# A change to a kernel

A Trainium2 kernel in raw Bass. Each change is traced through the code before it is run; then its result is given, and at the end why.

## The inputs

From the reference program:

~~~python
D_MODEL = 1024
BATCH = 1
SEQ = 256
DEPTH = 2
DEC_BATCH = 8
DEC_SEQ = 4
PAST_LEN = 256
PAGE_SIZE = 128
N_HEADS = 8
HEAD_DIM = D_MODEL // N_HEADS
IDX_HEADS = 8
IDX_DIM = 64
IDX_TOPK = 256
IDX_QBLOCK = 64
ATTN_SCALE = HEAD_DIM ** -0.5
ATTN_SPLITS = (N_HEADS * HEAD_DIM,
               2 * N_HEADS * HEAD_DIM,
               3 * N_HEADS * HEAD_DIM,
               3 * N_HEADS * HEAD_DIM + IDX_HEADS * IDX_DIM,
               3 * N_HEADS * HEAD_DIM + IDX_HEADS * IDX_DIM + IDX_DIM)
ATTN_IN = 3 * N_HEADS * HEAD_DIM + IDX_HEADS * IDX_DIM + IDX_DIM + IDX_HEADS
GM_CHUNK = 128
GM_WIDTH = D_MODEL
GM_GROUPS = 8
GM_GROUP_DIM = GM_WIDTH // GM_GROUPS
D_FF = 2816
N_EXPERTS = 8
TOP_K_EXPERTS = 2
D_FF_EXPERT = 3584
N_ATTN_LAYERS = (DEPTH + 1) // 2
N_GMLP_LAYERS = DEPTH // 2
EPS = 1e-6
NEG = -1e30
kernel_name = 'dsa_gmlp_hybrid_step'
~~~

The reference program's inputs, by name, type and shape:

~~~text
x_prompt: float32 [1, 256, 1024]
x_sample: float32 [8, 4, 1024]
cache_k: float32 [1, 20, 128, 8, 128]
cache_v: float32 [1, 20, 128, 8, 128]
cache_kidx: float32 [1, 20, 128, 64]
page_table: int32 [8, 2]
norm_mix: float32 [2, 1024]
norm_ffn: float32 [2, 1024]
attn_w_in: float32 [1, 1024, 3656]
attn_g_q: float32 [1, 128]
attn_g_k: float32 [1, 128]
attn_g_kidx: float32 [1, 64]
attn_w_out: float32 [1, 1024, 1024]
gm_w_in: float32 [1, 1024, 2048]
gm_ln_g: float32 [1, 1024]
gm_ln_b: float32 [1, 1024]
gm_w_s: float32 [1, 8, 128, 128]
gm_b_s: float32 [1, 8, 128]
gm_w_out: float32 [1, 1024, 1024]
ffn_w_gate: float32 [1, 1024, 2816]
ffn_w_up: float32 [1, 1024, 2816]
ffn_w_down: float32 [1, 2816, 1024]
moe_w_router: float32 [1, 1024, 8]
moe_w_gate: float32 [1, 8, 1024, 3584]
moe_w_up: float32 [1, 8, 1024, 3584]
moe_w_down: float32 [1, 8, 3584, 1024]
~~~

## The kernel

This version passes the check below. Parts that the changes do not touch are left out, as marked.

~~~python
import itertools
from contextlib import ExitStack
import concourse.bass as bass
from concourse import mybir
from concourse.alu_op_type import AluOpType as ALU
F32 = mybir.dt.float32
F32R = mybir.dt.float32r
I32 = mybir.dt.int32
ACT = mybir.ActivationFunctionType
AX = mybir.AxisListType
P = 128
D = 1024
KD = D // P
NP = 256
NSEQ, TS = 8, 4
NS = NSEQ * TS
T = NP + NS
ROWS = [P, P, NS]
H, HD = 8, 128
IH, ID = 8, 64
PAST = 256
PAGES = PAST // P
WS = PAST + TS
# ... lines 24 to 32 left out
NEG = -1e30
MARK = -3e38
MARKED = -2e38
SCALE = HD ** -0.5
MAXBLK = (T + P - 1) // P
# ... lines 38 to 43 stand in the diff
WD = 3
OW = 3
GATE, UP, DOWN = range(3)
HALF = SLOT // 2
BODY = []
# ... lines 49 to 61 left out
    def add(self, name, consumer):
        self.index[name] = len(self.order)
        self.order.append(consumer)
    def ap(self, name):
        return self.banks[self.index[name] % len(self.banks)]
    def full(self, name):
        return self.full_sem, self.index[name] + 1
    def freed(self, name):
        n = self.index[name]
        who = self.order[n]
        return self.freed_sem[who], self.order[:n + 1].count(who)
    def free_sem(self, name):
        return self.freed_sem[self.order[self.index[name]]]
    def room(self, engine, name):
        n = self.index[name] - len(self.banks)
        if n >= 0:
            who = self.order[n]
            engine.wait_ge(self.freed_sem[who], self.order[:n + 1].count(who))
def build(nc, a, out):
    ctx = ExitStack()
    def sem(name):
        return ctx.enter_context(nc.semaphore(name))
    def sb(name, shape, dt=F32, stack=None):
        return (stack or ctx).enter_context(nc.sbuf_tensor(name, shape, dt))
    def both(name, shape, stack=None):
        with ExitStack() as under:
            bits12 = sb(name + "_r", shape, F32R, stack=under)
        return sb(name, shape, stack=stack), bits12
    rings = [both(f"ring{i}", [P, SLOT]) for i in range(RING - 1)]
    idx = ExitStack()
    qiz = sb("qiz", [P, IH, T], stack=idx)
    qix = sb("qix", [P, NSEQ, IH, TS], stack=idx)
    kisq = sb("kisq", [P, T], stack=idx)
    rls = sb("rls", [P, 2, WS], stack=idx)
    selm4 = sb("selm4", [P, 2, NS, IH], stack=idx)
    idx.close()
    assert IH * T + NSEQ * NS + T + 2 * WS + 2 * NS * IH <= SLOT
# ... lines 99 to 105 stand in the diff
    upper = sb("upper", [P, P])
    iota = sb("iota", [P, P])
    epst = sb("epst", [P, 1])
    sum4 = sb("sum4", [P, NS])
    trunk = ExitStack()
# ... lines 111 to 117 left out
    early = ExitStack()
    hE, hE_r = both("hE", [P, KD, T], early)
    SEL0 = NS - 2 * TS
    under = ExitStack()
# ... lines 122 to 132 left out
    selw = sb("selw", [P, 2, NS], stack=early)
    kiT = sb("kiT", [P, T], stack=early)
    kitok = sb("kitok", [P, 3, ID], stack=early)
    sc0 = sb("sc0", [P, P], stack=early)
    sc1 = sb("sc1", [P, NP], stack=early)
    scs = sb("scs", [NS, WS], stack=early)
# ... lines 139 to 143 left out
    rl = big[:].rearrange("p (g c) -> p g c", g=6)
# ... lines 145 to 155 left out
    under = ExitStack()
# ... lines 157 to 160 left out
    sq2 = sb("sq2", [P, 2, T], stack=early)
    rt2 = sb("rt2", [P, 2, T], stack=early)
    qkv = ExitStack()
    wde = sb("wde", [P, WRING, 1024], F32R, stack=qkv)
    qkv.close()
    KT = sb("KT", [P, 2, H, P], stack=early)
    sm = sb("sm", [P, 2, CH], stack=early)
    st = sb("st", [P, 4, 8], stack=early)
    PT = sb("PT", [P, 2, CH], stack=early)
# ... lines 170 to 175 stand in the diff
    kip = sb("kip", [P, NSEQ * PAGES, 2, ID], stack=early)
    early.close()
    dense = ExitStack()
    wd = sb("wd", [P, WD, 1024], F32R, stack=dense)
    hL, hL_r = both("hL", [P, KD, T], dense)
    ffn = ExitStack()
# ... lines 182 to 189 left out
    gm = ExitStack()
# ... lines 191 to 266 left out
    a_full, a_act, a_dve = sem("a_full"), sem("a_act"), sem("a_dve")
    b_full, b_act, b_dve = sem("b_full"), sem("b_act"), sem("b_dve")
    A = Bank(banks[0:6], a_full, {"act": a_act, "dve": a_dve})
    B = Bank(banks[6:8], b_full, {"act": b_act, "dve": b_dve})
    w_in = [sem(f"w_in{i}") for i in range(RING)]
    x_in = [sem(f"x_in{i}") for i in range(3)]
    par_in, pt_in, kip_in, gm_in, wr_in, ws_in = (sem(n) for n in
        ("par_in", "pt_in", "kip_in", "gm_in", "wr_in", "ws_in"))
    const, zeros, chain, achain, pchain = (sem(n) for n in ("const", "zeros", "chain", "achain", "pchain"))
    sq_act, sq_dve, root, h_ready = (sem(n) for n in ("sq_act", "sq_dve", "root", "h_ready"))
# ... lines 277 to 282 stand in the diff
    v_head, v_tail, v_used, o_used = (sem(n) for n in ("v_head", "v_tail", "v_used", "o_used"))
    pair_ok, stat_zero, stat_head = (sem(n) for n in ("pair_ok", "stat_zero", "stat_head"))
    qz_ok = sem("qz_ok")
    stored, kv_stored = sem("stored"), sem("kv_stored")
    ln_ok, lnroot, ws_ok, wsS_ok = (sem(n) for n in ("ln_ok", "lnroot", "ws_ok", "wsS_ok"))
    mk_ok, mix_ok, ln_bad = (sem(n) for n in ("mk_ok", "mix_ok", "ln_bad"))
    moe_zero, neg_m1, ex_ok, sel_ok, items_ok = (sem(n) for n in ("moe_zero", "neg_m1", "ex_ok", "sel_ok", "items_ok"))
    d_head, d_tail, p_tail, d_used = (sem(n) for n in ("d_head", "d_tail", "p_tail", "d_used"))
    h_head, h_tail, hh_head, hh_tail = (sem(n) for n in ("h_head", "h_tail", "hh_head", "hh_tail"))
    q_head, q_tail, q_used = sem("q_head"), sem("q_tail"), sem("q_used")
    usq_ok, usum_ok, r_ok, rk_ok, silu_ok, prod_ok, gelu_ok = (sem(n) for n in
        ("usq_ok", "usum_ok", "r_ok", "rk_ok", "silu_ok", "prod_ok", "gelu_ok"))
    o_head, o_tail, wo_head, wo_tail, wo_used = (sem(n) for n in
        ("o_head", "o_tail", "wo_head", "wo_tail", "wo_used"))
    late_ok, cnt_ok, dup_ok, many = sem("late_ok"), sem("cnt_ok"), sem("dup_ok"), sem("many")
    second_hi = sem("second_hi")
    y_half = sem("y_half")
    hs_ok, gvo_ok, bs_ok = sem("hs_ok"), sem("gvo_ok"), sem("bs_ok")
    ss_zero, ss_ok, ssum_ok, rroot, uT_ok, wrg_ok = (sem(n) for n in
        ("ss_zero", "ss_ok", "ssum_ok", "rroot", "uT_ok", "wrg_ok"))
    t_full, pg_full, ga_full, sc_full = (sem(n) for n in ("t_full", "pg_full", "ga_full", "sc_full"))
    comb_ok, table_set, table_in, from_in, to_in, y_out = (sem(n) for n in
        ("comb_ok", "table_set", "table_in", "from_in", "to_in", "y_out"))
    x_set, z_set, xg_in, z_in, xtok_in = (sem(n) for n in ("x_set", "z_set", "xg_in", "z_in", "xtok_in"))
    end_stored = sem("end_stored")
    gathers, scatters, looks = sem("gathers"), sem("scatters"), sem("looks")
    heTh_ok, xgh_ok, hoh_ok, yh_ok = (sem(n) for n in ("heTh_ok", "xgh_ok", "hoh_ok", "yh_ok"))
    sg_ok, he_ok, heT_ok, xg_ok, pickT_ok, y_ok, pick_ok, sc_ok = (sem(n) for n in
        ("sg_ok", "he_ok", "heT_ok", "xg_ok", "pickT_ok", "y_ok", "pick_ok", "sc_ok"))
    SCORES = {3 + g: g for g in range(6)}
# ... lines 313 to 322 left out
    B.add("ki", "dve")
    B.add("kissq", "act")
    for q in range(4):
        A.add(("kipt", q), "act")
# ... lines 327 to 347 stand in the diff
    for m in range(3):
        for half in range(2):
            A.add(("kt", m, half), ("act", "dve")[half])
    for g in range(2):
# ... lines 352 to 435 left out
        last = min(4 * i + 3, NFB - 1)
# ... lines 437 to 452 left out
    for n, (name, _) in enumerate(stream):
# ... lines 454 to 462 left out
    F0 = len(quarters)
# ... lines 464 to 474 left out
    for n, (tile, _, _) in enumerate(quarters):
        first_of.setdefault(tile, n)
    VQ0 = first_of["v", 0]
    FD0, GU0, GV0, GU4, GO0 = (first_of[t] for t in (("fd", 0, 0), ("gu", 0), ("gv", 0), ("gu", 1), ("go", 0)))
    def in_tile(n, ring=ring):
        tile, kind, q = quarters[n]
        if kind == "rows":
# ... lines 482 to 488 left out
    def its_tails_ready(n):
        return (p_tail, n + 1) if n < F0 else (d_tail, n - F0 + 1)
    def its_heads(n):
        buf = wde[:, n % WRING, :] if n < F0 else wd[:, (n - F0) % WD, :]
# ... lines 493 to 498 stand in the diff
        place = KT[:].rearrange("p a h s -> p (a h s)") if b % 2 == 0 else \
            hE[:].rearrange("p k t -> p (k t)")[:, 0:PAGES * H * P]
        return place.rearrange("p (h g s) -> p h g s", h=H, g=PAGES)
    def of_pair(g, pg, e, part, bank=None):
        if bank is not None:
# ... lines 504 to 553 left out
    def _(sp):
        sp.dma_start(pt_i[0:1, :], a["page_table"].rearrange("(o b) n -> o (b n)", o=1)).then_inc(pt_in, 16)
        for m in range(1, 3):
            src = x_prompt[P * m:P * m + P, :] if m < 2 else x_sample
            sp.dma_start(xin[0:ROWS[m], m, :], src).then_inc(x_in[m], 16)
        for n, (name, _) in enumerate(stream):
            if held_before(n) is not None:
                sp.wait_ge(*stream[held_before(n)][1])
            if n == 1:
                sp.wait_ge(par_in, 16 * 8)
            if n == 3:
                sp.wait_ge(pt_in, 16)
                for j in range(NSEQ * PAGES):
                    pg = sp.value_load(pt_i[0:1, j:j + 1], min_val=0, max_val=n_pool - 1)
# ... lines 568 to 576 stand in the diff
                        sp.wait_ge(*A.freed((group, 2, half)))
                    for m in range(3):
                        sp.dma_start(rows_of(pair, m), rows[0:ROWS[m], m, :]).then_inc(kv_stored, 16)
            s, got = stream_slot(n), w_in[stream_slot(n)]
            if name == "qi":
                sp.dma_start(tile_cols(s, CH), cols(w_att, QI0, CH)).then_inc(got, 16)
            elif name == "kiwi":
                t = tile_cols(s, SMALLW)
                sp.dma_start(t[:, :, 0:ID], cols(w_att, KI0, ID)).then_inc(got, 16)
                sp.dma_start(t[:, :, ID:2 * ID], cols(w_att, KI0, ID)).then_inc(got, 16)
                sp.dma_start(t[:, :, 2 * ID:SMALLW], cols(w_att, WI0, IH)).then_inc(got, 16)
            elif name[0] in ("q", "k", "v"):
                c0 = {"q": Q0, "k": K0, "v": V0}[name[0]] + CH * name[1]
                sp.dma_start(tile_cols(s, CH), cols(w_att, c0, CH)).then_inc(got, 16)
            elif name[0] in ("kp", "vp"):
                for j in range(2 * PAGES):
                    pg = sp.value_load(pt_i[0:1, 4 * name[1] + j:4 * name[1] + j + 1], min_val=0, max_val=n_pool - 1)
                    src = cache[name[0]][bass.ds(pg, 1), :, :].rearrange("o s c -> (o s) c")
                    sp.dma_start(ring[s][:, D * j:D * j + D], src).then_inc(got, 16)
            elif name[0] == "wo":
                sp.dma_start(tile_cols(s, CH), cols(w_o, CH * name[1], CH)).then_inc(got, 16)
            elif name[0] in ("fg", "fu"):
                w = w_fg if name[0] == "fg" else w_fu
                width = min(CH, DFF - CH * name[1])
                sp.dma_start(tile_cols(s, width), cols(w, CH * name[1], width)).then_inc(got, 16)
            elif name[0] == "fd":
                _, half, part = name
# ... lines 604 to 607 left out
            elif name[0] in ("gv", "gu"):
                c0 = (D if name[0] == "gv" else 0) + CH * name[1]
                sp.dma_start(tile_cols(s, CH), cols(w_gi, c0, CH)).then_inc(got, 16)
            elif name[0] == "go":
                sp.dma_start(tile_cols(s, CH), cols(w_go, CH * name[1], CH)).then_inc(got, 16)
        def expert_tile(e, g, kind, c):
            s, got = expert_slot(g), w_in[expert_slot(g)]
            if kind != DOWN:
                w = a["moe_w_gate" if kind == GATE else "moe_w_up"][0]
                src = w[bass.ds(e, 1), :, CH * c:CH * c + CH].rearrange("o (k p) f -> p (o k) f", p=P)
                sp.dma_start(tile_cols(s, CH), src).then_inc(got, 16)
# ... lines 619 to 623 left out
        for g, (kind, c) in enumerate(PRO + BODY):
            if g < RING:
                sp.wait_ge(*stream[N0 + g - RING][1])
            else:
                sp.wait_ge(q_tail, U0 + 2 * (g - RING + 1))
            expert_tile(c // NCH, g, kind, c % NCH)
        sp.wait_ge(items_ok, 1)
        last_item = sp.value_load(cnt_i[0:1, 0:1], min_val=E - 1, max_val=ITEMS - 1)
        def expert_body(i, tiles):
            for t, (kind, c) in enumerate(tiles):
                g = len(PRO) + t
                sp.wait_ge(q_tail, i * HI + (U0 + 2 * (g - RING + 1)))
# ... lines 636 to 639 left out
        sp.wait_ge(sc_ok, 5)
        sp.dma_start(o_y[1][:, 0:CH], xtok[0:NS, 2, 0:CH]).then_inc(end_stored, 16)
        sp.wait_ge(end_stored, 16)
    @block.gpsimd
    def _(pool):
# ... lines 645 to 653 left out
        def select(t, op, fill, base, pattern, cm):
            return nc.gpsimd.affine_select(out=t, in_=t, compare_op=op, fill=fill, base=base, pattern=pattern,
                                           channel_multiplier=cm)
        memsets((ident[:], 0.0), (ones[:], 1.0), (epst[:], EPS))
        select(ident[:], ALU.not_equal, 1.0, 0, [[-1, P]], 1).then_inc(const, 1)
# ... lines 659 to 663 left out
        select(rep8[:].rearrange("k (j h t) -> k j h t", j=4, h=IH), ALU.not_equal, 1.0, 0,
               [[0, 4], [-1, IH], [0, TS]], 1)
        for g in range(2):
            select(selm4[:, g, :, :].rearrange("p (b t) h -> p b t h", t=TS), ALU.not_equal, 1.0, P * g,
                   [[-NS, NSEQ], [-1, TS], [-TS, IH]], 1)
        select(rep32[:].rearrange("k (j q) -> k j q", j=4), ALU.not_equal, 1.0, 0, [[0, 4], [-1, NS]], 1)
        select(rep4[:].rearrange("k (b t) -> k b t", t=TS), ALU.not_equal, 1.0, 0, [[0, NSEQ], [-1, TS]], 1)
        select(bmask[:], ALU.is_ge, 0.0, 0, [[-TS, NSEQ]], 1)
        link(select(vmask3[:], ALU.is_ge, 0.0, 0, [[-1, TS], [-TS, NSEQ]], 1))
        select(bmask[:], ALU.is_ge, 0.0, TS - 1, [[TS, NSEQ]], -1)
        select(vmask3[:], ALU.is_ge, 0.0, TS - 1, [[0, TS], [TS, NSEQ]], -1).then_inc(const, 1)
        pool.wait_ge(kip_in, 16 * NSEQ * PAGES)
        nc.gpsimd.tensor_copy(kip[:, :, 1, :], kip[:, :, 0, :]).then_inc(kip2_ok, 1)
        def tail_of(n):
# ... lines 678 to 691 stand in the diff
        nc.gpsimd.tensor_copy(qz[:, :, 0:TS].rearrange("p (h b) t -> p h b t", h=H),
                              qT[:, :, NP:T].rearrange("p h (b t) -> p h b t", t=TS)).then_inc(qz_ok, 1)
        pool.wait_ge(smask_ok, 2)
        select(sc0[:], ALU.is_ge, NEG, 0, [[-1, P]], 1)
        select(sc1[:], ALU.is_ge, NEG, P, [[-1, NP]], 1).then_inc(masked, 1)
# ... lines 697 to 699 left out
        for part in range(2):
            link(select(pair_pad[:, SEL0:SEL0 + H * NS].rearrange("p (h c) -> p h c", h=H)[:, :, 0:2 * TS]
# ... lines 702 to 708 left out
        select(wsT[:], ALU.is_ge, 0.0, 0, [[0, 8], [1, P]], -1).then_inc(ws_ok, 1)
# ... lines 710 to 719 left out
        last = nc.gpsimd.memset(htok[2 * NS:P, 4, :].bitcast(F32), 0.0)
# ... lines 721 to 752 left out
        for m in range(3):
            pool.dma_start(x_rows[P * m + P:P * m + P + ROWS[m], :], token_rows(m, 0).bitcast(F32)).then_inc(x_set, 16)
# ... lines 755 to 836 left out
    def _(act):
# ... lines 838 to 843 left out
        def copy(dst, src):
            return nc.scalar.activation(dst, src, ACT.Copy)
# ... lines 846 to 850 left out
        def heads_before(stop):
            while split[0] < stop:
# ... lines 853 to 857 left out
                copy(its_heads(n), in_tile(n)).then_inc(d_head, 1)
                split[0] += 1
        def h_heads(ready, seen, src=hL):
            for c in range(KD):
                act.wait_ge(ready, seen + c + 1)
                copy(hT_r[:, c, :], src[:, c, :]).then_inc(h_head, 1)
# ... lines 864 to 869 left out
        act.dma_start(small[34:35, 0:ID], a["attn_g_kidx"]).then_inc(par_in, 16)
        act.dma_start(small[34:35, ID:P], a["attn_g_kidx"]).then_inc(par_in, 16)
# ... lines 872 to 880 left out
        for c in range(KD):
            act.wait_ge(*A.full(("xt", c)))
            copy(xT[:, c, :], A.ap(("xt", c))[:, 0:T]).then_inc(a_act, 1)
# ... lines 884 to 888 left out
        def take_qi(p):
            act.wait_ge(*A.full(("qi", p)))
            bank = A.ap(("qi", p))
            for j in range(2):
                h, r = 2 * p + j, slice(ID * j, ID * j + ID)
                copy(qiz[r, h, :], bank[r, 0:T])
                last = copy(qix[r, :, h, :], bank[r, NP:T].rearrange("p (b t) -> p b t", t=TS))
            last.then_inc(a_act, 1)
        take_qi(0)
        act.wait_ge(*B.full(("ssq", 0)))
        nc.scalar.activation(rt[:], B.ap(("ssq", 0))[:, 0:T], ACT.Sqrt, bias=epst[:, 0:1], scale=1.0 / D)\
          .then_inc(b_act, 1)
# ... lines 901 to 903 left out
        heads_before(WRING)
        act.wait_ge(*B.full("ki"))
        nc.scalar.activation(kisq[:], B.ap("ki")[:, 0:T], ACT.Square).then_inc(kisq_ok, 1)
        for q in range(4):
            act.wait_ge(*A.full(("kipt", q)))
            copy(kipT[:, 4 * q:4 * q + 4, :], A.ap(("kipt", q))[:].rearrange("p (a s) -> p a s", a=4)).then_inc(a_act, 1)
        act.wait_ge(*B.full("kissq"))
# ... lines 911 to 942 stand in the diff
                nc.scalar.activation(rt2[:, j % 2, :], B.ap(("qkn", j))[:, 0:T], ACT.Sqrt, bias=epst[:, 0:1],
# ... lines 944 to 950 stand in the diff
        heads_before(F0)
        for m in range(3):
            act.wait_ge(*A.full(("v", m, 0)))
            copy(tok[0:ROWS[m], m, 0:CH], A.ap(("v", m, 0))[0:ROWS[m], :]).then_inc(a_act, 1)
        for m in range(3):
            act.wait_ge(*A.full(("kt", m, 0)))
            copy(ktok[0:ROWS[m], m, 0:CH], A.ap(("kt", m, 0))[0:ROWS[m], :]).then_inc(a_act, 1)
        def exps(u, rows, nh, w):
            act.wait_ge(neg_ok, u + 1)
            for j in range(nh):
                last = nc.scalar.activation(sm[0:rows, u % 2, w * j:w * j + w], sm[0:rows, u % 2, w * j:w * j + w],
                                            ACT.Exp, bias=st[0:rows, 2 * (u % 2), j:j + 1], scale=SCALE,
                                            accum_out=st[0:rows, 2 * (u % 2) + 1, j:j + 1])
            last.then_inc(exp_ok, 1)
        def take_kt(n):
# ... lines 966 to 968 left out
            copy(keys_of(n // 2)[:, 0:4, n % 2, :], A.ap(("ktr", n, 0))[:].rearrange("p (h s) -> p h s", h=4)).then_inc(a_act, 1)
        def value_head(n):
# ... lines 971 to 973 left out
            copy(value_heads(n), value_page(n)).then_inc(v_head, 1)
        def take_pair(i):
# ... lines 976 to 978 left out
            copy(so_sb[:, i % 2, 0:CH], A.ap(("ov", i, 0))[:]).then_inc(a_act, 1)
        def take_probabilities(u):
# ... lines 981 to 983 left out
            copy(PT[:, u % 2, :], A.ap(("pt", u))[:]).then_inc(a_act, 1)
        def take_unit(u):
# ... lines 986 to 988 left out
            copy(hT[:, mine[0]:mine[0] + nh, P * i:P * i + P],
                 A.ap(("o", u))[:, 0:nh * P].rearrange("p (h t) -> p h t", h=nh)).then_inc(a_act, 1)
# ... lines 991 to 1087 left out
        nc.scalar.activation(rk[0:NS, 2:3], sums[0:NS, T + 2 * E:T + 2 * E + 1], ACT.Sqrt, bias=epst[0:NS, 0:1],
                             scale=1.0 / D)
# ... lines 1090 to 1101 left out
        for half in range(2):
            heads_before(GV0 + QU * half + QU + WD)
            for m in range(3):
# ... lines 1105 to 1107 left out
                nc.scalar.activation(gv[0:r, m, CH * half:CH * half + CH], A.ap(("gv", m, half))[0:r, :], ACT.Gelu,
                                     scale=rk[0:r, m:m + 1]).then_inc(a_act, 1)
# ... lines 1110 to 1158 left out
        for half in range(2):
            if half:
                take_xtok(2, 1)
            for m in range(3):
                act.wait_ge(*A.full(("ho", m, half)))
                r = ROWS[m]
                nc.scalar.activation(token_rows(m, 0)[:, CH * half:CH * half + CH], A.ap(("ho", m, half))[0:r, :], ACT.Copy,
                                     scale=rtok[0:r, m:m + 1]).then_inc(hoh_ok, 1)
# ... lines 1167 to 1179 left out
        for m in range(3):
            nc.scalar.activation(ex[0:ROWS[m], m, :], ex[0:ROWS[m], m, :], ACT.Exp, bias=cden[0:ROWS[m], m, 0:1],
                                 scale=rtok[0:ROWS[m], m:m + 1], accum_out=cden[0:ROWS[m], m, 1:2]).then_inc(ex_ok, 1)
# ... lines 1183 to 1194 left out
        def act_body(i, tiles):
# ... lines 1196 to 1221 left out
            for half in range(2):
# ... lines 1223 to 1229 left out
                else:
                    nc.scalar.activation(ysb[:, part], banks[4 + half][:], ACT.Copy,
                                         scale=slots_to[:, 1:2].bitcast(F32))\
# ... lines 1233 to 1244 left out
    def _(dve):
# ... lines 1246 to 1259 left out
        def h_tail_of(c):
            turned[0] += 1
            dve.wait_ge(h_head, turned[0])
            v.tensor_tensor(hL_r[:, c, :], hL[:, c, :], hT_r[:, c, :].bitcast(F32), ALU.subtract).then_inc(h_tail, 1)
        def raw_tail(n, m, heads):
            turned[0] += 1
            dve.wait_ge(h_head, turned[0])
            v.scalar_tensor_tensor(out=hL_r[:, m, :], in0=xT[:, m, :], scalar=gT[:, 8 * n + m:8 * n + m + 1],
                                   in1=heads[:, m, :].bitcast(F32), op0=ALU.mult, op1=ALU.subtract).then_inc(h_tail, 1)
# ... lines 1269 to 1277 left out
        v.tensor_copy(gT[:], A.ap("par")[:, 0:35]).then_inc(a_dve, 1)
# ... lines 1279 to 1293 left out
        def take_qi(p):
# ... lines 1295 to 1300 left out
            last.then_inc(a_dve, 1)
# ... lines 1302 to 1311 left out
        v.tensor_copy(hs[:], hN[:, :, NP:T]).then_inc(hs_ok, 1)
        dve.wait_ge(*A.full("wi"))
        v.tensor_scalar(wi[:], A.ap("wi")[:, 0:2 * IH].rearrange("p (m h) -> p m h", m=2), IH ** -0.5, None, ALU.mult)
        v.tensor_scalar(wiT[:], A.ap("wi")[0:IH, 64:64 + NS], IH ** -0.5, None, ALU.mult).then_inc(a_dve, 1)
        dve.wait_ge(*B.full("ki"))
        for c in range(KD):
            dve.wait_ge(h_head, c + 1)
            v.tensor_tensor(hE_r[:, c, :], hN[:, c, :], hT_r[:, c, :].bitcast(F32), ALU.subtract).then_inc(h_tail, 1)
        dve.wait_ge(*B.freed("kissq"))
        link(v.reciprocal(rt[:], rt[:]))
        v.scalar_tensor_tensor(out=kiT[:], in0=B.ap("ki")[:, 0:T], scalar=gT[:, 34:35], in1=rt[:],
                               op0=ALU.mult, op1=ALU.mult).then_inc(b_dve, 1)
        dve.wait_ge(*A.freed("wi"))
        dve.wait_ge(*A.full("wrep"))
# ... lines 1326 to 1334 stand in the diff
            for i, scx in ((0, sc0), (1, sc1)):
                w = P * (i + 1)
                per = CH // w
# ... lines 1338 to 1344 stand in the diff
                    else:
                        ins = v.scalar_tensor_tensor(out=scx[:], in0=src, scalar=wi[:, i, h:h + 1], in1=scx[:],
                                                     op0=ALU.mult, op1=ALU.add)
                    if h == IH - 1:
                        ins.then_inc(score_ok, 1)
                        dve.wait_ge(score_ok, i + 1)
# ... lines 1351 to 1354 left out
        def rounds():
            for r in range(TOPK_S // 8 + 1):
                last = r == TOPK_S // 8
                link(v.max(m8[0:NS, :], scs[:]))
# ... lines 1359 to 1362 left out
            dve.wait_ge(masked, 1)
# ... lines 1364 to 1368 left out
            v.tensor_scalar(sc0[:], sc0[:], MARKED, NEG, ALU.is_gt, ALU.mult).then_inc(smask_ok, 1)
            v.tensor_scalar(sc1[:], sc1[:], MARKED, NEG, ALU.is_gt, ALU.mult).then_inc(smask_ok, 1)
            link(v.tensor_scalar(scs[:], scs[:], MARKED, NEG, ALU.is_gt, ALU.mult))
            link(v.tensor_tensor(scs[:, PAST:WS], scs[:, PAST:WS], madd_t[:], ALU.min))
            v.tensor_copy(madd_s[:, 0:PAST], scs[:, 0:PAST])
            link(v.tensor_scalar(scs[:, PAST:WS], scs[:, PAST:WS], NEG, None, ALU.subtract))
            own = madd_s[:, PAST:PAST + NS].rearrange("p (b t) -> p b t", t=TS)
            link(v.tensor_tensor(own, scs[:, PAST:WS].unsqueeze(1).broadcast_to([NS, NSEQ, TS]),
                                 bmask[:].unsqueeze(2).broadcast_to([NS, NSEQ, TS]), ALU.mult))
            v.tensor_scalar(madd_s[:, PAST:PAST + NS], madd_s[:, PAST:PAST + NS], NEG, None, ALU.add).then_inc(mk_ok, 1)
            yield
        choosing = itertools.chain(scores(), rounds())
        for n in range(16):
            dve.wait_ge(*B.freed(("qkn", n)))
            link(v.reciprocal(rt2[:, n % 2, :], rt2[:, n % 2, :]))
            dst, g = (qT, 32) if n < 8 else (kT, 33)
            v.scalar_tensor_tensor(out=dst[:, n % 8, :], in0=A.ap(("qk", n))[:, 0:T], scalar=gT[:, g:g + 1],
                                   in1=rt2[:, n % 2, :], op0=ALU.mult, op1=ALU.mult).then_inc(a_dve, 1)
            if n == 3:
                take_sample_scores()
            if n == V_AT:
                dve.wait_ge(*A.full(("vs", 1)))
                v.tensor_copy(tok[:, 2, CH:D], A.ap(("vs", 1))[:]).then_inc(a_dve, 1)
            for _ in range(0 if n < 4 else 1 if n < 9 else 2):
                next(choosing, None)
        for _ in choosing:
            pass
        for name, dst in (("v", tok), ("kt", ktok)):
            for m in range(3):
                r = ROWS[m]
                dve.wait_ge(*A.full((name, m, 1)))
                v.tensor_copy(dst[0:r, m, CH:D], A.ap((name, m, 1))[0:r, :]).then_inc(a_dve, 1)
        def softmax_in(u, rows, nh, w, bank, mask, freed=a_dve):
            half = sm[0:rows, u % 2, 0:nh * w].rearrange("p (h w) -> p h w", h=nh)
            if u >= 2:
                dve.wait_ge(*A.full(("pt", u - 2) if u - 2 < NU else ("spt", u - 2 - NU)))
            v.tensor_tensor(half, bank[0:rows, 0:nh * w].rearrange("p (h w) -> p h w", h=nh),
                            mask.unsqueeze(1).broadcast_to([rows, nh, w]), ALU.add).then_inc(freed, 1)
            return half
        def softmax_max(u, rows, nh, half, ready):
            dve.wait_ge(*ready)
            link(v.tensor_reduce(st[0:rows, 2 * (u % 2), 4:4 + nh], half, AX.X, ALU.max))
            v.tensor_scalar(st[0:rows, 2 * (u % 2), 0:nh], st[0:rows, 2 * (u % 2), 4:4 + nh], -SCALE, None, ALU.mult)\
# ... lines 1412 to 1417 left out
        def take_kt(n):
# ... lines 1419 to 1421 left out
            v.tensor_copy(keys_of(n // 2)[:, 4:8, n % 2, :], A.ap(("ktr", n, 1))[:].rearrange("p (h s) -> p h s", h=4))\
             .then_inc(a_dve, 1)
# ... lines 1424 to 1427 left out
        def take_pair(i):
# ... lines 1429 to 1431 left out
            v.tensor_copy(so_sb[:, i % 2, CH:D], A.ap(("ov", i, 1))[:]).then_inc(a_dve, 1)
        dve.wait_ge(masked, 2)
        for b in range(NSEQ):
            if b == NU:
                dve.wait_ge(*A.full("mrep"))
                v.tensor_copy(maddr[:], A.ap("mrep")[:, 0:PAST + NS]).then_inc(a_dve, 1)
# ... lines 1438 to 1577 left out
        for _ in norming:
# ... lines 1579 to 1756 left out
    def _(pe):
        mm = nc.tensor.matmul
        tr = nc.tensor.transpose
# ... lines 1760 to 1807 left out
        def project_tokens_split(name, half, n0, tails, seen=None):
# ... lines 1809 to 1827 left out
            mm(A.ap((name, 2, half))[0:NS, :], sum4[:], sums[:, 2, CH * half:CH * half + CH], start=True, stop=True)\
                .then_inc(a_full, 1)
        start_counters(pe, q_used)
        pe.wait_ge(const, 1)
        for _ in range(15):
            mm(B.ap(("ssq", 0))[:, 0:P], ones[:], ident[:], start=True, stop=True)
        pe.wait_ge(par_in, 16 * 8)
        tr(A.ap("par")[:, 0:35], small[:], ident[0:35, 0:35]).then_inc(a_full, 1)
        for m in range(3):
            pe.wait_ge(x_in[m], 16)
        for c in range(KD):
# ... lines 1839 to 1842 left out
            last.then_inc(a_full, 1)
# ... lines 1844 to 1851 left out
        for p in range(2):
            project(("qi", p), w3("qi"), P * p, (hg_ready, 1) if p == 0 else None, hE)
            if p == 1:
                B.room(pe, ("ssq", 0))
                pe.wait_ge(sq_dve, 1)
                mm(B.ap(("ssq", 0))[:, 0:T], ones[:], hT[:, 0, :], start=True, stop=True).then_inc(b_full, 1)
        weights("kiwi")
        A.room(pe, "wi")
        for p in range(2, 4):
# ... lines 1861 to 1865 left out
            last.then_inc(a_full, 1)
# ... lines 1867 to 1870 left out
        last.then_inc(a_full, 1)
        read.then_inc(b_full, 1)
        pe.wait_ge(kip2_ok, 1)
        for q in range(4):
            A.room(pe, ("kipt", q))
            for j in range(4):
                last = tr(A.ap(("kipt", q))[:, P * j:P * j + P],
                          kip[:, 4 * q + j, :, :].rearrange("p a d -> p (a d)"), ident[:])
            last.then_inc(a_full, 1)
# ... lines 1880 to 1882 left out
        mm(A.ap("wrep")[:, 0:NS], rep8[:], wiT[:], start=True, stop=True).then_inc(a_full, 1)
        B.room(pe, "kissq")
        pe.wait_ge(kieps_ok, 1)
        mm(B.ap("kissq")[:, 0:T], ident[:], kieps[:], start=True, stop=False)
        pe.wait_ge(kisq_ok, 1)
# ... lines 1888 to 1930 stand in the diff
                    A.room(pe, ("vs", half))
                    weights(("v", half))
                    for c in range(KD):
                        rows = slice(NS * (c % 4), NS * (c % 4) + NS)
                        last = mm(A.ap(("vs", half))[rows, :], hs[:, c, :], w3(("v", half))[:, c, :],
                                  start=(c < 4), stop=(c >= 4), skip_group_check=True)
# ... lines 1937 to 1950 stand in the diff
            for half in range(2):
                to_tokens(("kt", m, half), kT, m, half, A.freed(("qk", 15)))
        pe.wait_ge(*A.freed(("v", 2, 0)))
        pe.wait_ge(*A.freed(("v", 2, 1)))
        def keys_turn(n):
            weights(("kp", n // 4))
            page = ring[slot[("kp", n // 4)]][:, D * (n % 4):D * (n % 4) + D]
            for q in range(2):
                A.room(pe, ("ktr", n, q))
                for j in range(4):
                    h = 4 * q + j
                    last = tr(A.ap(("ktr", n, q))[:, P * j:P * j + P], page[:, P * h:P * h + P], ident[:])
                last.then_inc(a_full, 1)
        def keys_dot(b):
# ... lines 1965 to 1969 left out
            for h in range(H):
                g, rows, q0 = h // 4, slice(NS * (h % 4), NS * (h % 4) + NS), NS * (NSEQ * h + b) - TS * b
# ... lines 1972 to 1975 left out
                if b == NSEQ - 1 and h % 4 == 3:
                    last.then_inc(b_full, 1)
            if b < NSEQ - 1:
                last.then_inc(kt_free, 1)
        def turn_probabilities(u):
# ... lines 1981 to 1984 left out
            last.then_inc(a_full, 1)
        def values_of_unit(u):
# ... lines 1987 to 1994 left out
            last.then_inc(a_full, 1)
# ... lines 1996 to 1998 left out
        for h in range(H):
            rows = slice(NS * (h % 4), NS * (h % 4) + NS)
            mm(B.ap(("ss", h // 4))[rows, PAST:PAST + NS], qT[:, h, NP:T], kT[:, h, NP:T], start=True, stop=False,
               skip_group_check=True)
        for b in range(NSEQ):
            if b == NU:
                A.room(pe, "mrep")
                pe.wait_ge(mk_ok, 1)
                mm(A.ap("mrep")[:, 0:PAST + NS], rep32[:], madd_s[:], start=True, stop=True).then_inc(a_full, 1)
# ... lines 2008 to 2058 left out
        def heads_of_pair(i):
            final = i == NSEQ // 2 - 1
            for h in range(H):
                if h % 4 == 0:
                    pe.wait_ge(*A.freed(("ov", i, h // 4)))
                rows, c0 = slice(NS * (h % 4), NS * (h % 4) + NS), SEL0 + NS * h - 2 * TS * i
# ... lines 2065 to 2069 left out
        for h in range(H):
            rows = slice(NS * (h % 4), NS * (h % 4) + NS)
# ... lines 2072 to 2131 left out
        for half in range(2):
            A.room(pe, ("gvs", half))
            weights(("gv", half))
            for c in range(KD):
                rows = slice(NS * (c % 4), NS * (c % 4) + NS)
# ... lines 2137 to 2171 left out
        def router(chunks):
            for c in chunks:
                pe.wait_ge(*A.freed(("go", c)))
            for c in chunks:
                rows = slice(NS * (c % 4), NS * (c % 4) + NS)
# ... lines 2177 to 2227 left out
        def gather_columns(half, bank):
            for m, low in ((0, 0), (0, 1), (1, 0), (1, 1), (2, 0)):
# ... lines 2230 to 2233 left out
                rows = token_rows(m, low) if m < 2 else htok[:, 4, :]
# ... lines 2235 to 2372 left out
~~~

## The check

Each version is built for the chip and then run in the instruction-level simulator with its race detector on. The run must end, and the outputs must be finite and agree with the reference within bounds. A version can fail by a data race, a semaphore race, a deadlock, NaN or inf, wrong values, a read of memory that it has not written, or a refusal by the build. The simulator fills memory that was never written with NaN and refuses most reads of bytes that still belong to an earlier tile.

## Change 1, to the kernel above

~~~diff
--- before.py
+++ after.py
@@ -38,6 +38,8 @@
 ITEMS = E * MAXBLK
 FAR = 1000.0
 V_AT = 11
+SQ = 3
+LAG = 2
 QU = 4
 WRING = 4
 NV = 5
@@ -99,7 +101,8 @@
     rings += [both(f"ring{RING - 1}", [P, SLOT])]
     ring, ring_r = zip(*rings)
     ident = sb("ident", [P, P])
-    ones = sb("ones", [P, P])
+    ones_r = sb("ones", [P, P], F32R)
+    ones = ones_r[:].bitcast(F32)
     under = ExitStack()
     hs = sb("hs", [P, KD, NS], stack=under)
     under.close()
@@ -170,6 +173,8 @@
     pt_i = sb("pt_i", [1, NSEQ * PAGES], I32, stack=early)
     under = ExitStack()
     tok = sb("tok", [P, 3, D], stack=under)
+    with ExitStack() as norms:
+        sqs = sb("sqs", [P, 2 * SQ, T], F32R, stack=norms)
     qz = sb("qz", [P, H * NSEQ, NS], stack=under)
     under.close()
     kipT = sb("kipT", [P, NSEQ * PAGES, P], stack=early)
@@ -277,6 +282,7 @@
     par_ok, kisq_ok, kiroot, kiT_ok, kip2_ok, kieps_ok = (sem(n) for n in ("par_ok", "kisq_ok", "kiroot", "kiT_ok", "kip2_ok", "kieps_ok"))
     hg_ready = sem("hg_ready")
     score_ok, masked, smask_ok, selw_ok = (sem(n) for n in ("score_ok", "masked", "smask_ok", "selw_ok"))
+    sqh_ok, sql_ok = sem("sqh_ok"), sem("sql_ok")
     qsq, qroot, qk_ok = (sem(n) for n in ("qsq", "qroot", "qk_ok"))
     neg_ok, exp_ok, p_ok = (sem(n) for n in ("neg_ok", "exp_ok", "p_ok"))
     kt_free, part_used, own_ok = sem("kt_free"), sem("part_used"), sem("own_ok")
@@ -327,21 +333,22 @@
     A.add("wrep", "dve")
     for n in range(16):
         A.add(("qk", n), "dve")
-        if n:
-            B.add(("qkn", n - 1), "act")
+        if n >= LAG:
+            B.add(("qkn", n - LAG), "act")
         if n == 1:
-            A.add("kio", "act")
-            A.add(("iss", 0), "act")
+            B.add("kio", "act")
+            B.add(("iss", 0), "act")
         elif n == 2:
-            A.add(("iss", 1), "act")
+            B.add(("iss", 1), "act")
         elif n == 3:
-            A.add("isel", "dve")
+            B.add("isel", "dve")
         if n in SCORES:
-            A.add(("is", SCORES[n]), "act")
+            B.add(("is", SCORES[n]), "act")
         elif n == V_AT:
             A.add(("vs", 0), "act")
             A.add(("vs", 1), "dve")
-    B.add(("qkn", 15), "act")
+    for n in range(16 - LAG, 16):
+        B.add(("qkn", n), "act")
     for half in range(2):
         for m in range(3):
             A.add(("v", m, half), ("act", "dve")[half])
@@ -493,6 +500,10 @@
         return buf.rearrange("p (c f) -> p c f", c=2 if quarters[n][1] == "rows" else KD)
     def value_page(n, ring=ring):
         return ring[slot["vp", n // 4]][:, D * (n % 4):D * (n % 4) + D]
+    def square_head(n):
+        return sqs[:, n % SQ, :]
+    def square_tail(n):
+        return sqs[:, SQ + n % SQ, :]
     def value_heads(n):
         return vh[:, (2, 0, 1, 3, 4)[n % NV], :]
     def keys_of(b):
@@ -568,9 +579,9 @@
                     sp.dma_start(kip[:, j, 0, :], a["cache_kidx"][0][bass.ds(pg, 1), :, :].rearrange("o s d -> (o s) d"))\
                       .then_inc(kip_in, 16)
             if n == RING + 1:
-                sp.wait_ge(*A.full(("is", 5)))
+                sp.wait_ge(*B.full(("is", 5)))
                 sp.wait_ge(*A.freed("wrep"))
-                sp.wait_ge(*A.freed("isel"))
+                sp.wait_ge(*B.freed("isel"))
             if name == ("vp", 3):
                 for group, pair, rows in (("v", o_v, tok), ("kt", o_k, ktok)):
                     for half in range(2):
@@ -678,14 +689,26 @@
             pool.wait_ge(d_head, n + 1)
             nc.gpsimd.tensor_tensor(in_tile(n, ring_r), in_tile(n), its_heads(n).bitcast(F32), ALU.subtract)\
               .then_inc(p_tail, 1)
-        for n in range(VQ0):
+        def low_square(n):
+            if n >= SQ:
+                pool.wait_ge(*B.full(("qkn", n - SQ)))
+            pool.wait_ge(sqh_ok, n + 1)
+            nc.gpsimd.tensor_tensor(square_tail(n), sq2[:, n % 2, :], square_head(n).bitcast(F32), ALU.subtract)\
+              .then_inc(sql_ok, 1)
+        for n in range(WRING):
             tail_of(n)
-        pool.wait_ge(score_ok, 2)
-        select(sc0[:], ALU.is_ge, NEG, 0, [[-1, P]], 1)
-        select(sc1[:], ALU.is_ge, NEG, P, [[-1, NP]], 1).then_inc(masked, 1)
-        pool.wait_ge(*A.full(("vs", 1)))
-        for n in range(VQ0, F0):
+        for n in range(16):
+            low_square(n)
+            if n == VQ0 - WRING:
+                pool.wait_ge(*A.full(("vs", 1)))
+            tail_of(n + WRING)
+            if n == 12:
+                pool.wait_ge(score_ok, 2)
+                select(sc0[:], ALU.is_ge, NEG, 0, [[-1, P]], 1)
+                select(sc1[:], ALU.is_ge, NEG, P, [[-1, NP]], 1).then_inc(masked, 1)
+        for n in range(VQ0 + WRING, F0):
             tail_of(n)
+        pool.wait_ge(*B.full(("qkn", 15)))
         pool.wait_ge(*A.freed(("kipt", 3)))
         memsets((qz[:], 0.0))
         pool.wait_ge(*A.freed(("qk", H - 1)))
@@ -911,32 +934,36 @@
         nc.scalar.activation(rt[:], B.ap("kissq")[:, 0:T], ACT.Sqrt, scale=1.0 / P).then_inc(b_act, 1)
         def take_indexer(n):
             if n == 1:
-                act.wait_ge(*A.full("kio"))
-                kio = A.ap("kio")[:, 0:3 * P].rearrange("p (m d) -> p m d", m=3)
+                act.wait_ge(*B.full("kio"))
+                kio = B.ap("kio")[:, 0:3 * P].rearrange("p (m d) -> p m d", m=3)
                 copy(kitok[:, 0:2, :], kio[:, 0:2, 0:ID])
-                copy(kitok[0:NS, 2, :], kio[0:NS, 2, 0:ID]).then_inc(a_act, 1)
+                copy(kitok[0:NS, 2, :], kio[0:NS, 2, 0:ID]).then_inc(b_act, 1)
             if n in (1, 2):
                 g = n - 1
-                act.wait_ge(*A.full(("iss", g)))
-                nc.scalar.activation(rls[:, g, :], A.ap(("iss", g))[:, 0:WS], ACT.Relu, scale=ID ** -0.5)\
-                  .then_inc(a_act, 1)
+                act.wait_ge(*B.full(("iss", g)))
+                nc.scalar.activation(rls[:, g, :], B.ap(("iss", g))[:, 0:WS], ACT.Relu, scale=ID ** -0.5)\
+                  .then_inc(b_act, 1)
             elif n in SCORES:
                 g = SCORES[n]
                 act.wait_ge(h_tail, KD)
-                act.wait_ge(*A.full(("is", g)))
-                nc.scalar.activation(rl[:, g, :], A.ap(("is", g))[:], ACT.Relu, scale=ID ** -0.5).then_inc(a_act, 1)
+                act.wait_ge(*B.full(("is", g)))
+                nc.scalar.activation(rl[:, g, :], B.ap(("is", g))[:], ACT.Relu, scale=ID ** -0.5).then_inc(b_act, 1)
             elif n == V_AT:
                 act.wait_ge(*A.full(("vs", 0)))
                 copy(tok[:, 2, 0:CH], A.ap(("vs", 0))[:]).then_inc(a_act, 1)
-        for n in range(17):
+        for n in range(16 + LAG):
             if n < 16:
                 act.wait_ge(*A.full(("qk", n)))
                 if n >= 2:
-                    act.wait_ge(*B.full(("qkn", n - 2)))
+                    act.wait_ge(sql_ok, n - 1)
                 nc.scalar.activation(sq2[:, n % 2, :], A.ap(("qk", n))[:, 0:T], ACT.Square).then_inc(qsq, 1)
+                if n >= SQ:
+                    act.wait_ge(*B.full(("qkn", n - SQ)))
+                act.wait_ge(qsq, n + 1)
+                copy(square_head(n), sq2[:, n % 2, :]).then_inc(sqh_ok, 1)
                 heads_before(n + 1 + WRING)
-            if n >= 1:
-                j = n - 1
+            if n >= LAG:
+                j = n - LAG
                 act.wait_ge(*B.full(("qkn", j)))
                 if j >= 2:
                     act.wait_ge(*A.freed(("qk", j - 2)))
@@ -944,7 +971,7 @@
                                      scale=1.0 / HD).then_inc(b_act, 1)
             take_indexer(n)
             if n == 9:
-                act.wait_ge(*A.freed("kio"))
+                act.wait_ge(*B.freed("kio"))
                 for m in range(3):
                     store(rows_of(o_ki, m), kitok[0:ROWS[m], m, :])
         nc.scalar.activation(rt[0:1, 0:1], epst[0:1, 0:1], ACT.Exp)
@@ -1326,9 +1353,9 @@
         v.tensor_tensor(selw[:, 0, :], selm[:, 0, :], A.ap("wrep")[:, 0:NS], ALU.mult)
         v.tensor_tensor(selw[:, 1, :], selm[:, 1, :], A.ap("wrep")[:, 0:NS], ALU.mult).then_inc(a_dve, 1)
         def take_sample_scores():
-            dve.wait_ge(*A.full("isel"))
-            v.tensor_copy(scs[:], A.ap("isel")[0:NS, 0:WS]).then_inc(a_dve, 1)
-            dve.wait_ge(*A.freed("isel"))
+            dve.wait_ge(*B.full("isel"))
+            v.tensor_copy(scs[:], B.ap("isel")[0:NS, 0:WS]).then_inc(b_dve, 1)
+            dve.wait_ge(*B.freed("isel"))
             link(v.tensor_tensor(scs[:, PAST:WS], scs[:, PAST:WS], vmask[:], ALU.mult))
             link(v.tensor_tensor(scs[:, PAST:WS], scs[:, PAST:WS], madd_t[:], ALU.add))
         def scores():
@@ -1338,7 +1365,7 @@
                 for h in range(IH):
                     g, j = (h // per, h % per) if i == 0 else (2 + h // per, h % per)
                     if j == 0:
-                        dve.wait_ge(*A.freed(("is", g)))
+                        dve.wait_ge(*B.freed(("is", g)))
                     src = rl[:, g, w * j:w * j + w]
                     if h == 0:
                         ins = v.tensor_scalar(scx[:], src, wi[:, i, h:h + 1], None, ALU.mult)
@@ -1888,43 +1915,43 @@
         mm(B.ap("kissq")[:, 0:T], ones[:], kisq[:], start=False, stop=True).then_inc(b_full, 1)
         def indexer(n):
             if n == 1:
-                A.room(pe, "kio")
+                B.room(pe, "kio")
                 pe.wait_ge(*B.freed("ki"))
                 for m in range(3):
-                    last = tr(A.ap("kio")[0:ROWS[m], P * m:P * m + P], kiT[:, P * m:P * m + ROWS[m]], ident[:])
-                last.then_inc(a_full, 1)
+                    last = tr(B.ap("kio")[0:ROWS[m], P * m:P * m + P], kiT[:, P * m:P * m + ROWS[m]], ident[:])
+                last.then_inc(b_full, 1)
                 pe.wait_ge(*A.freed(("qi", 2)))
                 pe.wait_ge(*A.freed(("qi", 3)))
             if n in (1, 2):
                 g = n - 1
-                A.room(pe, ("iss", g))
+                B.room(pe, ("iss", g))
                 for j in range(4):
                     b = 4 * g + j
-                    rows = A.ap(("iss", g))[NS * j:NS * j + NS, :]
+                    rows = B.ap(("iss", g))[NS * j:NS * j + NS, :]
                     q = qix[:, b, :, :].rearrange("p h t -> p (h t)")
                     pe.wait_ge(*A.freed(("kipt", b // 2)))
                     mm(rows[:, 0:PAST], q, kipT[:, 2 * b:2 * b + 2, :].rearrange("p a s -> p (a s)"),
                        start=True, stop=True)
                     last = mm(rows[:, PAST:WS], q, kiT[:, NP + TS * b:NP + TS * b + TS], start=True, stop=True)
-                last.then_inc(a_full, 1)
+                last.then_inc(b_full, 1)
             if n == 3:
-                A.room(pe, "isel")
+                B.room(pe, "isel")
                 pe.wait_ge(*A.freed("wrep"))
                 for g in range(2):
-                    pe.wait_ge(*A.freed(("iss", g)))
-                    last = mm(A.ap("isel")[0:NS, 0:WS], selw[:, g, :], rls[:, g, :], start=(g == 0), stop=(g == 1))
-                last.then_inc(a_full, 1)
+                    pe.wait_ge(*B.freed(("iss", g)))
+                    last = mm(B.ap("isel")[0:NS, 0:WS], selw[:, g, :], rls[:, g, :], start=(g == 0), stop=(g == 1))
+                last.then_inc(b_full, 1)
             if n in SCORES:
                 g = SCORES[n]
-                A.room(pe, ("is", g))
+                B.room(pe, ("is", g))
                 i = 0 if g < 2 else 1
                 w = P * (i + 1)
                 per = CH // w
                 for j in range(per):
                     h = (g if i == 0 else g - 2) * per + j
-                    last = mm(A.ap(("is", g))[:, w * j:w * j + w], qiz[:, h, P * i:P * i + P], kiT[:, 0:w],
+                    last = mm(B.ap(("is", g))[:, w * j:w * j + w], qiz[:, h, P * i:P * i + P], kiT[:, 0:w],
                               start=True, stop=True)
-                last.then_inc(a_full, 1)
+                last.then_inc(b_full, 1)
             if n == V_AT:
                 pe.wait_ge(hs_ok, 1)
                 for half in range(2):
@@ -1937,14 +1964,17 @@
                     last.then_inc(a_full, 1)
         def head_ssq(n):
             B.room(pe, ("qkn", n))
-            pe.wait_ge(qsq, n + 1)
-            mm(B.ap(("qkn", n))[:, 0:T], ones[:], sq2[:, n % 2, :], start=True, stop=True).then_inc(b_full, 1)
+            pe.wait_ge(sqh_ok, n + 1)
+            mm(B.ap(("qkn", n))[:, 0:T], ones_r[:], square_head(n), start=True, stop=False)
+            pe.wait_ge(sql_ok, n + 1)
+            mm(B.ap(("qkn", n))[:, 0:T], ones_r[:], square_tail(n), start=False, stop=True).then_inc(b_full, 1)
         for n in range(16):
             project_split(("qk", n), n, hE_r, 1 if n == 0 else None)
-            if n:
-                head_ssq(n - 1)
+            if n >= LAG:
+                head_ssq(n - LAG)
             indexer(n)
-        head_ssq(15)
+        for n in range(16 - LAG, 16):
+            head_ssq(n)
         for half in range(2):
             project_tokens_split("v", half, VQ0 + QU * half, hE_r)
         for m in range(3):
~~~

### Trace

1. The diff, hunk by hunk:
 - Constants `SQ = 3`, `LAG = 2`.
 - `ones_r` is an F32R tensor and `ones` its F32 bitcast.
 - `sqs` [128, 6, 288] F32R is placed after `tok` and released before `qz`.
 - New semaphores `sqh_ok`, `sql_ok`.
 - The registration loop lags `qkn` by two and moves `kio`, `iss`, `isel`, `is` from `A` (banks 0-5) to `B` (banks 6-7).
 - Helpers `square_head` and `square_tail`.
 - SP waits move from `A` to `B`.
 - Pool interleaves `low_square` with `tail_of`, and waits for `qkn` 15 before the `qz` memset.
 - ACT adds the head copy, lags the root, and frees indexer banks through `b_act`.
 - DVE takes `isel` and waits for `is` through `B`.
 - PE's indexer uses `B`/`b_full`; `head_ssq` becomes two F32R matmuls, lagged.

2. `ones`. Is it written before it is read? Pool's `memsets(... (ones[:], 1.0) ...)` writes through the bitcast, the same bytes that `ones_r` names. `pe.wait_ge(const, 1)` comes before the first matmul on it. The value 1.0 survives any narrowing of mantissa. Closed.

3. `sqs` placement. One slot is 288*4 = 1152 bytes, six are 6912; `qz` is 64*32*4 = 8192, so `sqs` lies inside `qz`'s extent. With offsets from `tok`: `tok` 0-12288, `sqs` 12288-19200. After `under.close()`, `kipT` takes 0-8192 and `kip` 8192-16384. So `sqs` overlaps `kip` pages 8 to 15. Can the first head write hit pages that PE still reads? ACT waits `A.full(("kipt", q))` for q = 0..3 before its `qk` loop, and that increment sits on the last transpose, with matmuls completing in order on PE as the Trainium skill's TensorE page states. Pool's tail write follows `sqh_ok`, hence the same ACT waits. The later `qz` memset follows `B.full(("qkn", 15))`, the last reader of `sqs`. Closed by those waits.

4. Reuse of `sqs` and `sq2`. Head n uses slot n % 3. ACT waits `B.full(("qkn", n - SQ))` before writing slot 0 again at n = 3; Pool waits the same for slot 3. `sq2[:, n % 2, :]` at n = 2 is rewritten after `sql_ok >= 1`, when Pool has read index 0; ACT's own earlier read of index 0 finished before `sqh_ok` 1, which Pool had awaited. The copy waits `qsq >= n + 1` for the square. Ordered.

5. Pool's tails. `WRING` = 4: tails 0-3 first, then iteration n does `low_square(n)` and tail n + 4. If `VQ0` is 16 (four tiles of four quarters, as the `qk` indexing uses), n = 12 waits for `vs` 1 and then takes tail 16, the first v quarter; n = 15 takes 19; the last loop starts at 20. Tail n + 4 needs `d_head >= n + 5`, which ACT gives at iteration n by `heads_before(n + 5)`, after `sqh_ok`. This chain by itself does not block.

6. Does registration order match issue order on `B`? Let `ki` have index k. Then `kissq` k+1, `kio` k+2, `iss0` k+3, `qkn0` k+4, `iss1` k+5, `qkn1` k+6, `isel` k+7, `is0` k+8, `qkn2` k+9, `is1` k+10, `qkn3` k+11, on to `is5` k+18, `qkn7` k+19, `qkn15` k+27. PE at trip n runs project, `head_ssq(n - 2)`, `indexer(n)`: n = 1 gives `kio`, `iss0`; n = 2 `qkn0`, `iss1`; n = 3 `qkn1`, `isel`, `is0`; n = 4 `qkn2`, `is1`. It matches. ACT's `b_act` order is `kio`, `iss0`, `qkn0`, `iss1`, `qkn1`, `is0`, `qkn2`: a match too. `isel` is the one new entry with consumer "dve".

7. Room in two banks. `B.room` for an entry waits for the entry two earlier.
 - `kio` waits for `ki`, freed by DVE's `kiT` write; `iss0` for `kissq`.
 - `qkn0` waits for `kio`, `iss1` for `iss0`, `qkn1` for `qkn0`' predecessor in that parity. Correction: `qkn1` is k+6, so it waits for k+4, which is `qkn0`.
 - `isel` (k+7) waits for `iss1`, freed by ACT at n = 2. `is0` (k+8) waits for `qkn1`, freed by ACT at n = 3.
 - `qkn2` (k+9) waits for k+7, `isel`. Its release is `b_dve`.

8. When does DVE free `isel`? The line is in `take_sample_scores`: `v.tensor_copy(scs[:], B.ap("isel")[0:NS, 0:WS]).then_inc(b_dve, 1)`. It is called by `if n == 3: take_sample_scores()` inside DVE's loop over n, whose first line is `dve.wait_ge(*B.freed(("qkn", n)))`. So DVE must pass that wait for n = 0, 1, 2 and 3 before it reads `isel`.
 - `freed(("qkn", 2))` needs ACT's root of `qkn2`, which first waits `B.full(("qkn", 2))`.
 - That needs PE's matmul in `head_ssq(2)` at trip n = 4, which stands behind `B.room(pe, ("qkn", 2))`.
 - That room waits for the `b_dve` increment of `isel`.
 
 PE waits for DVE, DVE for ACT, ACT for PE.

9. Can another increment open it? `freed` for "dve" counts the "dve" entries up to `isel`; each earlier one has its own increment (`ki` with the `kiT` write), and any later DVE increment on `b_dve` comes after the blocked wait in DVE's program. `choosing` is not advanced for n < 4 (`0 if n < 4`), and it holds no `isel` release in its printed lines. Nothing on DVE runs ahead of its wait, since a wait holds that engine's stream. In the old layout `isel` sat in six banks of `A`, where the entry needing its bank came six later (`is0`, `qk4`, `is1`, `qk5`, `is2`, `qk6`), and `qkn2` and `qkn3` did not depend on it. The move to two banks closes the cycle on every schedule.

10. Remaining places, briefly. SP's wait on `B.full(("is", 5))` and `B.freed("isel")` keeps its meaning, though it is never met. `kitok` stores wait `B.freed("kio")`, the matching count. The F32R operands have the forms the passing code already gives `hE_r`, and both halves of the accumulation use one bank with start then stop.

11. Weighing. The accesses to `sqs`, `sq2` and `ones` are ordered by the lines named. The cycle at `qkn2` is certain: PE at trip 4, ACT at its root of `qkn2`, DVE at n = 2. The forecast is a deadlock, met before any output is complete.

Verdict before the run: it deadlocks (chance of passing: 3 in 100).

### Result

The version deadlocked.

~~~text
DeadlockException: Deadlock detected!
simulate(): machine quiescent with 12 timeline(s) still parked — deadlock:
  Core 0: PE waits for DVE, DVE waits for ACT, ACT waits for PE.
  The program has branches, so an instruction said to be still to come may never run.
  Core 0: PE is stuck at I-5339 (EventSemaphore, just before kernel.py:1968): b_dve (Sem105) is 1 and must be >= 2. DVE I-3304 (TensorCopy, kernel.py:1357) would add 1, but comes 4 instructions after I-3296, where DVE is stuck; 5 more instructions would add to it.
  Core 0: DVE is stuck at I-3296 (Reciprocal, kernel.py:1410): b_act (Sem104) is 8 and must be >= 9. ACT I-1706 (Activation, kernel.py:970) would add 1, but comes 1 instruction after I-1705, where ACT is stuck; 22 more instructions would add to it.
  Core 0: ACT is stuck at I-1705 (EventSemaphore, just before kernel.py:970): b_full (Sem103) is 10 and must be >= 11. PE I-5342 (Ma
~~~

## Trying a fix

Step 8 found it: PE's `b_dve` >= 2 is `room` for `qkn2`, DVE's `b_act` >= 9 its root, and ACT's `b_full` >= 11 (line cut) its matmul. DVE must read `isel` before awaiting `qkn2`, and after `qkn1`, which precedes `isel` on PE: at n = 1.

~~~diff
--- before.py
+++ after.py
@@ -1412,5 +1412,5 @@
             v.scalar_tensor_tensor(out=dst[:, n % 8, :], in0=A.ap(("qk", n))[:, 0:T], scalar=gT[:, g:g + 1],
                                    in1=rt2[:, n % 2, :], op0=ALU.mult, op1=ALU.mult).then_inc(a_dve, 1)
-            if n == 3:
+            if n == 1:
                 take_sample_scores()
             if n == V_AT:
~~~

At n = 1 DVE has only `qkn0` and `qkn1` behind it, and `isel` needs no later DVE release: `iss1` comes from ACT at n = 2. The `b_dve` order stays. The risk is Pool's wait for `score_ok` at n = 12, which closes a second cycle if the left-out yields put the last score beyond DVE's n = 12. The left-out step count decides this; the likely layout is short enough. Chance of passing: 77 in 100.

The patched version passed the check.

The run confirms the patch, though not on a chip. It cures the cycle: PE issues `isel` before `qkn2`, which DVE awaits next. "DVE must read `isel` ... after `qkn1`" is false as a must: by the printed lines, a read at n = 0 closes no cycle either. The forecast guessed at left-out yields; the pass shows no cycle at Pool's `score_ok` wait, but not the yield count.

## Why change 1 failed

The rule that decides the case comes from the code: `room` makes PE wait for the release of the entry as many places earlier as the group has banks, so a consumer in `B` has to release an entry without first waiting for the one two places later. Before the change, the six banks of `A` protected these lines: the bank of `isel` was next wanted by `qk6`.

A chip would hang as well: the Trainium skill's page on debugging hangs lists an unsatisfiable set of semaphore waits as a cause.

The trace in hindsight. The forecast of the trace was right. Step 8 decided it, resting on the indices of step 6 and the two-bank arithmetic of step 7, and the `b_dve` count of the message agrees with step 9. Step 5 rested on an assumed `VQ0` of 16. The orderings of `sqs` and `sq2` in steps 3 and 4 are not settled by the deadlocked run beyond its stop at `qkn2`; the patched version keeps those lines and passed, which supports them in the simulator only.

To carry over. When an entry moves to a smaller ring of banks, find the entry that next needs its bank, and check that the consumer frees the moved entry without first waiting for that later one, or for anything that the producer issues after it.
